# A change to a kernel

A Trainium2 kernel in Tile. Each change is traced through the code before it is run; then its result is given, and at the end why.

## The inputs

From the reference program:

~~~python
D_MODEL = 1024
BATCH = 1
SEQ = 256
DEPTH = 2
DEC_BATCH = 1
DEC_SEQ = 512
PAST_LEN = 128
M_HEADS = 4
M_QK_DIM = 256
M_V_DIM = 256
M_CHUNK = 128
M_IN = 2 * M_HEADS * M_QK_DIM + 2 * M_HEADS * M_V_DIM + 4 * M_HEADS
A_HEADS = 16
A_KV_HEADS = 4
A_GROUP = A_HEADS // A_KV_HEADS
A_HEAD_DIM = 64
WINDOW = 128
A_BLOCK = 128
A_SPAN = A_BLOCK + 2 * WINDOW
A_IN = A_HEADS * A_HEAD_DIM + 2 * A_KV_HEADS * A_HEAD_DIM
NUM_BUCKETS = 32
MAX_DISTANCE = 128
D_FF = 2816
CONV_WIDTH = 3
EPS = 1e-6
N_MIXERS = 2
N_MLSTM_LAYERS = (DEPTH + 1) // 2
N_ATTN_LAYERS = DEPTH // 2
kernel_name = 'hybrid_mlstm_swa_convffn_encoder'
_drawn_inputs = setup_inputs
def setup_inputs(seed: int = 0) -> dict:
    key = jax.random.key(seed)
    ks = jax.random.split(key, 24)
    nrm = lambda k, shape, s: jax.random.normal(k, shape, jnp.float32) * s
    d = D_MODEL
    ig_bias = nrm(ks[6], (N_MLSTM_LAYERS, 2, 1, M_HEADS), 0.1)
    f_bias = 3.0 + 3.0 * jax.random.uniform(ks[7], (N_MLSTM_LAYERS, 2, 1, M_HEADS), jnp.float32)
    b_gate = jnp.concatenate([ig_bias, f_bias], axis=2).reshape(N_MLSTM_LAYERS, 4 * M_HEADS)
    return {
        'x_prompt': nrm(ks[0], (BATCH, SEQ, d), 1.0),
        'x_sample': nrm(ks[1], (DEC_BATCH, DEC_SEQ, d), 1.0),
        'c_prompt': nrm(ks[2], (BATCH, d), 1.0),
        'c_sample': nrm(ks[3], (DEC_BATCH, d), 1.0),
        'adaln_w': nrm(ks[4], (DEPTH, d, 6 * d), 0.5 * d ** -0.5),
        'adaln_b': nrm(ks[5], (DEPTH, 6 * d), 0.02),
        'norm_g': 1.0 + nrm(ks[8], (DEPTH, 2, d), 0.05),
        'mlstm_w_in': nrm(ks[9], (N_MLSTM_LAYERS, d, M_IN), d ** -0.5),
        'mlstm_b_gate': b_gate,
        'mlstm_head_g': 1.0 + nrm(ks[10], (N_MLSTM_LAYERS, M_HEADS, M_V_DIM), 0.05),
        'mlstm_w_out': nrm(ks[11], (N_MLSTM_LAYERS, M_HEADS * M_V_DIM, d), (M_HEADS * M_V_DIM) ** -0.5),
        'attn_w_in': nrm(ks[12], (N_ATTN_LAYERS, d, A_IN), d ** -0.5),
        'attn_sink': nrm(ks[13], (N_ATTN_LAYERS, A_HEADS), 0.5),
        'attn_w_out': nrm(ks[14], (N_ATTN_LAYERS, A_HEADS * A_HEAD_DIM, d), (A_HEADS * A_HEAD_DIM) ** -0.5),
        'rel_bias': nrm(ks[15], (NUM_BUCKETS, A_HEADS), 0.5),
        'ffn_w_up': nrm(ks[16], (DEPTH, d, 2 * D_FF), d ** -0.5),
        'ffn_conv_w': nrm(ks[17], (DEPTH, CONV_WIDTH, 2 * D_FF), CONV_WIDTH ** -0.5),
        'ffn_conv_b': nrm(ks[18], (DEPTH, 2 * D_FF), 0.02),
        'ffn_w_down': nrm(ks[19], (DEPTH, D_FF, d), D_FF ** -0.5),
        'final_g': 1.0 + nrm(ks[20], (d,), 0.05),
    }
def setup_inputs(seed=0):
    import zlib
    import numpy as np
    out = dict(_drawn_inputs(seed))
    spreads = {}
    factors = {'mlstm_head_g': 6.641, 'attn_sink': 40.988, 'rel_bias': 2.807, 'ffn_conv_b': 7.192}
    for name, (base, spread) in spreads.items():
        noise = np.random.default_rng([zlib.crc32(name.encode()), seed]).standard_normal(out[name].shape)
        drawn = base * np.exp(spread * noise) if base else spread * noise
        out[name] = __import__('jax').numpy.asarray(drawn.astype(out[name].dtype))
    for name, factor in factors.items():
        out[name] = (out[name] * factor).astype(out[name].dtype)
    return out
~~~

## The kernel

This version passes the check below. Parts that the changes do not touch are left out, as marked.

~~~python
from contextlib import ExitStack, contextmanager
import numpy as np
import concourse.bacc as bacc
import concourse.bass as bass
import concourse.tile as tile
from concourse import mybir
from concourse.bass_utils import run_bass_kernel_spmd
F32 = mybir.dt.float32
R = mybir.dt.float32r
AF = mybir.ActivationFunctionType
ALU = mybir.AluOpType
P = 128
D = 1024
KC = D // P
T = 768
SEQS = ((256, 768), (0, 256))
SAMPLE, PROMPT = (256, 768, 0), (0, 256, 1)
RANGES = ((256, 512, 0), (512, 768, 0), PROMPT)
H = T // 2
HALVES = ((0, H, None), (H, T, None))
GAP = 4
TG = T + GAP
DEPTH = 2
FF = 2816
FC = FF // P
NPART = FC // 2
EPS = 1e-6
LAG = 3
GROUP = 3
AHEAD = 6
HELD = float("inf")
BIG = 1.0e30
WINDOW = 128
NG = 0
AB = NG + 32
CW = AB + 96
CB = CW + 264
HG = CB + 88
FG = HG + 8
SK = FG + 8
BG = SK + 16
CT = BG + 2
NCST = CT + 16
ID = 0
MF = ID + P
MB = MF + P
OH = MB + P
NKC = OH + 512
U_MIN = 0
U_MOUT = 16
U_AIN = 20
U_AOUT = 26
U_FFN = 30
N_UNITS = U_FFN + DEPTH * NPART * 3
PAIRED = (0, 4, 1, 5, 2, 6, 3, 7)
def col(t):
    return t + (GAP if t >= 256 else 0)
def pieces(c0, c1):
    return [(max(c0, s0), min(c1, s1), q) for q, (s0, s1) in enumerate(SEQS) if max(c0, s0) < min(c1, s1)]
class Norm:
    def __init__(self, net, xt, rng, apply, on_pe=2, last=False, adds=None):
        self.net, self.xt, self.rng, self.apply = net, xt, rng, apply
        self.adds = adds or net.nc.gpsimd
        self.n = rng[1] - rng[0]
        self.sums = []
        self.on_pe = on_pe
        self.last = last
    def x(self, c):
        return self.xt[c // 4][:, c % 4, self.rng[0] : self.rng[1]]
    def square(self, c):
        net = self.net
        sq = net.tmp([P, self.n])
        net.nc.scalar.activation(sq, self.x(c), AF.Square)
        self.sums.append(sq)
        if 2 <= len(self.sums) and self.count < KC - self.on_pe:
            acc = self.sums[0]
            self.adds.tensor_tensor(acc, acc, self.sums.pop(), ALU.add)
        self.count += 1
    count = 0
    def stages(self):
# ... lines 81 to 87 left out
        r = net.nt.tile([P, nb], F32, tag="nr", name=net.nm("nr"), bufs=3)
# ... lines 89 to 96 left out
        for b in range(nb):
            net.mm(pr[:, b * P : (b + 1) * P], r[:, b : b + 1].to_broadcast([P, P]), net.ident, True, True)
        yield from self.apply(self.x, pr, self.rng)
    def run(self):
        for c in range(KC):
            self.square(c)
        for _ in self.stages():
            pass
class Net:
    def __init__(self, tc, ctx, io):
        self.tc, self.nc, self.io = tc, tc.nc, io
        pool = lambda n, **k: ctx.enter_context(tc.tile_pool(name=n, bufs=1, **k))
        self.cp = pool("consts")
        self.hp = pool("acts")
        self.stg = pool("stage")
        self.big = pool("big")
        self.nt = pool("normtmp")
# ... lines 114 to 120 left out
    def start(self, rng, gen):
        self.pend.append([next(gen), rng, gen])
    def tick(self, us):
        for p in list(self.pend):
            if p[0] is not HELD:
                p[0] -= us
            if p[0] <= 0:
                p[0] = next(p[2], None)
                if p[0] is None:
                    self.pend.remove(p)
    def advance(self, rng, until=None):
        for p in list(self.pend):
            while p[1] == rng and p[0] != until:
                p[0] = next(p[2], None)
                if p[0] is None:
                    self.pend.remove(p)
                if until is None:
                    break
    def take(self, rng):
        (p,) = [p for p in self.pend if p[1] == rng]
        self.pend.remove(p)
        return p[2]
    def ready(self, rng):
        for p in list(self.pend):
            if p[1][0] < rng[1] and rng[0] < p[1][1]:
                for _ in p[2]:
                    pass
                self.pend.remove(p)
    def nm(self, s):
        self.n += 1
        return f"{s}_{self.n}"
    @contextmanager
    def banks(self, fixed):
        with self.tc.tile_pool(name="ps", bufs=1, space=bass.MemoryType.PSUM) as self.pb:
            self.bank = [self.pb.tile([P, 512], F32, name=self.nm("ps")) for _ in range(4)] if fixed else None
            yield
    def ps(self):
        if self.bank is None:
            return self.pb.tile([P, 512], F32, tag="ps", name=self.nm("ps"), bufs=4)
        self.turn += 1
        return self.bank[self.turn % 4]
    def pa(self):
        return self.psp.tile([P, 512], F32, tag="pa", name=self.nm("pa"), bufs=4)
    def slab(self, shape, dt=F32):
        return self.big.tile(shape, dt, tag="slab", name=self.nm("slab"), bufs=6)
    def tmp(self, shape, dt=F32):
        return self.nt.tile(shape, dt, tag="nt", name=self.nm("nt"), bufs=8)
    def cst(self, col, n=1):
        return self.cstt[:, col : col + n]
    def mm(self, out, lhsT, rhs, start, stop):
        self.nc.tensor.matmul(out, lhsT, rhs, start=start, stop=stop)
    def fp_copy_split(self, hi, lo, src, scale=None):
        nc = self.nc
        if scale is None:
            nc.scalar.copy(hi, src)
            return nc.vector.tensor_tensor(lo, src, hi.bitcast(F32), ALU.subtract)
        else:
            nc.scalar.activation(hi, src, AF.Copy, scale=scale)
            return nc.vector.scalar_tensor_tensor(lo, src, scale, hi.bitcast(F32), ALU.mult, ALU.subtract)
    def raw(self, src):
        t = self.stg.tile([P, 1024], F32, tag="raw", name=self.nm("raw"), bufs=5)
        self.nc.sync.dma_start(t, src)
        return t
    def load(self, u, h):
        return self.raw(self.io["w"][u, :, h * 1024 : (h + 1) * 1024])
    def split(self, src):
        hi = self.stg.tile([P, 1024], R, tag="whi", name=self.nm("whi"), bufs=3)
        lo = self.stg.tile([P, 1024], R, tag="wlo", name=self.nm("wlo"), bufs=3)
        self.fp_copy_split(hi, lo, src)
        return hi, lo
    def halves(self, u):
        for h in range(2):
            yield h, self.early.pop((u, h), None) or self.split(self.load(u, h))
    def prefetch(self, u):
        for h in range(2):
            self.early[u, h] = self.split(self.load(u, h))
    def step(self, gen, n=1):
        for _ in range(n):
            next(gen, None)
    def gemmT(self, w, q, act=None):
        for o in self.gemmT_steps(w, q, act):
            pass
        self.tick((5.2, 2.6)[q])
        return o
    def gemmT_steps(self, w, q, act=None):
        s0, s1 = SEQS[q]
        wh, wl = (t.rearrange("p (k m) -> p k m", k=KC) for t in w)
        ps = self.ps()
        o = ps[:, : s1 - s0]
        for k in range(KC):
            if act is None:
                ah, al = self.hh[:, k, s0:s1], self.hl[:, k, s0:s1]
            else:
                ah, al = act(k, s0, s1)
            self.mm(o, wh[:, k], ah, k == 0, False)
            self.mm(o, wh[:, k], al, False, False)
            self.mm(o, wl[:, k], ah, False, k == KC - 1)
            yield o
    def window(self, items):
        bank = {}
        for rng in RANGES:
            self.ready(rng)
            c0, c1, q = rng
            s0, s1 = SEQS[q]
            for i, (w, consume) in enumerate(items):
                if (i, q) not in bank:
                    bank[i, q] = self.pa() if q else self.ps()
                wh, wl = (t.rearrange("p (k m) -> p k m", k=KC) for t in w)
                o = bank[i, q][:, c0 - s0 : c1 - s0]
                for k in range(KC):
                    ah, al = self.hh[:, k, c0:c1], self.hl[:, k, c0:c1]
                    self.mm(o, wh[:, k], ah, k == 0, False)
                    self.mm(o, wh[:, k], al, False, False)
                    self.mm(o, wl[:, k], ah, False, k == KC - 1)
                self.tick(2.6)
                if c1 == s1:
                    consume(q, bank[i, q][:, : s1 - s0])
    def gemmN(self, u, evac):
        ws = []
        for _, (hi, lo) in self.halves(u):
            ws.append((hi.rearrange("p (k m) -> p k m", k=4), lo.rearrange("p (k m) -> p k m", k=4)))
        for t in range(T // P):
            ps = self.ps()
            o = ps[:, :256]
            for k in range(KC):
                wh, wl = ws[k // 4]
                ah, al = self.hh[:, k, t * P : (t + 1) * P], self.hl[:, k, t * P : (t + 1) * P]
                self.mm(o, ah, wh[:, k % 4], k == 0, False)
                self.mm(o, al, wh[:, k % 4], False, False)
                self.mm(o, ah, wl[:, k % 4], False, k == KC - 1)
            evac(t, o)
    def setup(self):
        nc, io, cp = self.nc, self.io, self.cp
        self.cstt = cp.tile([P, NCST], F32, name="cstt")
        nc.sync.dma_start(self.cstt, io["cst"])
        self.kct = cp.tile([P, 3 * P], F32, name="kct")
        nc.sync.dma_start(self.kct[:, :P], io["kc"][:, :P])
        self.ident = self.kct[:, ID : ID + P]
        self.ones = cp.tile([P, P], F32, name="ones")
        nc.vector.memset(self.ones, 1.0)
        self.inv = cp.tile([P, 2], F32, name="inv")
        nc.vector.memset(self.inv, 1.0 / D)
        self.mhalf = cp.tile([P, 8], F32, name="mhalf")
        nc.vector.memset(self.mhalf, -0.5)
        self.silc = cp.tile([P, KC, 32], F32, name="silc")
        nc.vector.memset(self.silc, 0.0)
        nc.scalar.activation(
            self.silc[:, :, 0:2], self.cst(CT, 16).rearrange("p (k s) -> p k s", s=2), AF.Silu
        )
        self.mod = [cp.tile([P, 48, 2], F32, name=f"mod{l}") for l in range(DEPTH)]
        self.gain = [[cp.tile([P, KC, 2], F32, name=f"gain{l}{i}") for i in range(2)] for l in range(DEPTH)]
        self.zh = self.hp.tile([P, 4, 4, H], R, name="zh")
        self.zl = self.hp.tile([P, 4, 4, H], R, name="zl")
        flat = lambda z: z.rearrange("p a b c -> p (a b c)").rearrange("p (k t) -> p k t", k=KC)
        self.hh, self.hl = flat(self.zh), flat(self.zl)
    def load_x(self, src, ranges=RANGES, xt=None):
        xt = xt or [self.slab([P, 4, T]) for _ in range(2)]
        for c0, c1, _ in ranges:
            for i in range(2):
                self.nc.sync.dma_start(xt[i][:, :, c0:c1], src[:, 4 * i : 4 * i + 4, c0:c1])
        return xt
    def save_x(self, xt, dst, rng):
        c0, c1, _ = rng
        for i in range(2):
            self.nc.sync.dma_start(dst[:, 4 * i : 4 * i + 4, c0:c1], xt[i][:, :, c0:c1])
    def adaln(self, l, th):
        nc = self.nc
        hold = None
        def fetch(i):
            nonlocal hold
            k, h = divmod(i, 2)
            c0 = th * 2048 + h * 1024
            src = self.io["adaln_w"][l, k * P : (k + 1) * P, c0 : c0 + 1024]
            if k < 2:
                return self.raw(src)
            z = (i - 4) % 3
            if z == 0:
                hold = self.slab([P, 3, 1024])
            nc.sync.dma_start(hold[:, z], src)
            return hold[:, z]
        ps = self.ps()
        for i in range(2 * KC):
            k, h = divmod(i, 2)
            cur = fetch(i)
            for g in range(2):
                r0 = 32 * (2 * h + g)
                self.mm(
                    ps[r0 : r0 + 32, :], self.silc[:, k, :], cur[:, g * 512 : (g + 1) * 512], k == 0, k == KC - 1
                )
            if i < 2 * KC - 1 and h:
                yield
        sb = self.stg.tile([P, 2, 256], F32, tag="raw", name=self.nm("sb"), bufs=5)
        sb = [sb[:, z] for z in range(2)]
        nc.vector.tensor_copy(sb[0], ps[:, :256])
        nc.scalar.copy(sb[1], ps[:, 256:])
        pt = self.ps()
        for b in range(4):
            nc.tensor.transpose(
                pt[:, b * P : (b + 1) * P], sb[b // 2][:, (b % 2) * P : (b % 2 + 1) * P], self.ident
            )
        src = pt.rearrange("p (b g s) -> p g b s", b=4, g=4)[:, :, :, 0:2]
        dst = self.mod[l][:, th * 16 : (th + 1) * 16, :].rearrange("p (g b) s -> p g b s", g=4)
        ab = self.cst(AB + 48 * l + 16 * th, 16).rearrange("p (g b) -> p g b", g=4)
        for s in range(2):
            nc.vector.tensor_tensor(dst[:, :, :, s], src[:, :, :, s], ab, ALU.add)
        if th == 0:
            for s in range(2):
                nc.vector.scalar_tensor_tensor(
                    self.gain[l][0][:, :, s],
                    self.mod[l][:, 8:16, s],
                    1.0,
                    self.cst(NG + 16 * l, 8),
                    ALU.add,
                    ALU.mult,
                )
        yield
    def adaln_g(self, l, grp):
        nc = self.nc
        fetch = lambda k: self.raw(
            self.io["adaln_w"][l, k * P : (k + 1) * P, grp * 1024 : (grp + 1) * 1024]
        )
        part = [fetch(0), fetch(1)]
        yield
        ps = self.ps()
        for k in range(0, KC, 2):
            with self.tc.manual_schedule(engines={mybir.EngineType.PE}):
                for z in (1, 0):
                    for g in range(4):
                        self.mm(
                            ps[32 * g : 32 * g + 32, :256], self.silc[:, k + z, :],
                            part[z][:, g * 256 : (g + 1) * 256], k + 1 - z == 0, k + 1 - z == KC - 1,
                        )
            if k < KC - 2:
                part = [fetch(k + 2), fetch(k + 3)]
                yield
                yield
        sb = self.stg.tile([P, 2, P], F32, tag="raw", name=self.nm("sb"), bufs=5)
        nc.vector.tensor_copy(sb[:, 0], ps[:, :P])
        nc.scalar.copy(sb[:, 1], ps[:, P : 2 * P])
        pt = self.ps()[:, : 2 * P]
        for b in range(2):
            nc.tensor.transpose(pt[:, b * P : (b + 1) * P], sb[:, b], self.ident)
        src = pt.rearrange("p (b g s) -> p g b s", b=2, g=4)
        dst = self.mod[l][:, grp * 8 : (grp + 1) * 8, :].rearrange("p (g b) s -> p g b s", g=4)
        ab = self.cst(AB + 48 * l + 8 * grp, 8).rearrange("p (g b) -> p g b", g=4)
        for s in range(2):
            nc.vector.tensor_tensor(dst[:, :, :, s], src[:, :, :, s], ab, ALU.add)
        i = {1: 0, 4: 1}.get(grp)
        if i is not None:
            for s in range(2):
                nc.vector.scalar_tensor_tensor(
                    self.gain[l][i][:, :, s], self.mod[l][:, grp * 8 : (grp + 1) * 8, s], 1.0,
                    self.cst(NG + (2 * l + i) * 8, 8), ALU.add, ALU.mult,
                )
        yield
    def adaln_v(self, l, pool):
        nc = self.nc
        stt = nc.vector.scalar_tensor_tensor
        rows = [(grp, k) for grp in range(6) for k in range(KC)]
        fetch = lambda grp, k: self.raw(
            self.io["adaln_w"][l, k * P : (k + 1) * P, grp * 1024 : (grp + 1) * 1024]
        )
        raw = fetch(*rows[0])
        yield
        for grp, k in rows:
            if k == 0:
                acc = pool.tile([P, 2, 1024], F32, tag="ada", name=self.nm("ada"), bufs=1)
            row = raw
            if (grp, k) != rows[-1]:
                raw = fetch(*rows[grp * KC + k + 1])
            for s in range(2):
                w = self.silc[:, k, s : s + 1]
                if k == 0:
                    nc.vector.tensor_scalar(acc[:, s], row, w, None, ALU.mult)
                else:
                    stt(acc[:, s], row, w, acc[:, s], ALU.mult, ALU.add)
            if k < KC - 1:
                yield
                continue
            ps = self.ps()
            for s in range(2):
                for b in range(2):
                    r0 = 32 * (2 * s + b)
                    self.mm(ps[r0 : r0 + 32, :], self.ones[:, :32], acc[:, s, b * 512 : (b + 1) * 512], True, True)
            sb = self.stg.tile([P, 2, 256], F32, tag="raw", name=self.nm("sb"), bufs=5)
            sb = [sb[:, z] for z in range(2)]
            nc.vector.tensor_copy(sb[0], ps[:, :256])
            nc.scalar.copy(sb[1], ps[:, 256:])
            pt = self.ps()
            for t in range(4):
                nc.tensor.transpose(
                    pt[:, t * P : (t + 1) * P], sb[t // 2][:, (t % 2) * P : (t % 2 + 1) * P], self.ident
                )
            src = pt.rearrange("p (t g s) -> p g t s", t=4, g=4)[:, :, :, 0]
            ab = self.cst(AB + 48 * l + 8 * grp, 8).rearrange("p (b t) -> p b t", b=2)
            dst = self.mod[l][:, grp * 8 : (grp + 1) * 8, :].rearrange("p (b t) s -> p b t s", b=2)
            for s in range(2):
                nc.vector.tensor_tensor(dst[:, :, :, s], src[:, 2 * s : 2 * s + 2], ab, ALU.add)
            i = {1: 0, 4: 1}.get(grp)
            if i is not None:
                for s in range(2):
                    stt(
                        self.gain[l][i][:, :, s], self.mod[l][:, grp * 8 : (grp + 1) * 8, s], 1.0,
                        self.cst(NG + (2 * l + i) * 8, 8), ALU.add, ALU.mult,
                    )
            yield
    def modulated(self, l, i):
        nc = self.nc
        def apply(x, pr, rng):
            c0, c1, q = rng
            for c in range(KC):
                t = self.tmp([P, c1 - c0])
                sh = self.mod[l][:, 24 * i + c, q : q + 1]
                nc.vector.scalar_tensor_tensor(t, x(c), self.gain[l][i][:, c, q : q + 1], pr, ALU.mult, ALU.mult)
                hi, lo = self.hh[:, c, c0:c1], self.hl[:, c, c0:c1]
                nc.scalar.activation(hi, t, AF.Identity, bias=sh)
                nc.vector.scalar_tensor_tensor(lo, t, sh, hi.bitcast(F32), ALU.add, ALU.subtract)
            return ()
        return apply
    def scaled(self, x, pr, rng):
        for c in range(KC):
            self.nc.vector.tensor_tensor(x(c), x(c), pr, ALU.mult)
        return ()
    def modulate(self, xt, rng, l, i):
        c0, c1, q = rng
        for c in range(KC):
            x = xt[c // 4][:, c % 4, c0:c1]
            self.nc.vector.tensor_scalar(
                x, x, self.gain[l][i][:, c, q : q + 1], self.mod[l][:, 24 * i + c, q : q + 1], ALU.mult, ALU.add
            )
            self.fp_copy_split(self.hh[:, c, c0:c1], self.hl[:, c, c0:c1], x)
    def output(self, x, pr, rng):
        nc = self.nc
        side = self.tmp([P, rng[1] - rng[0]])
        nc.scalar.copy(side, pr)
        for c in range(KC):
            if c in (2, 5, 7):
                nc.scalar.activation(x(c), x(c), AF.Copy, scale=self.cst(FG + c))
                nc.gpsimd.tensor_tensor(x(c), x(c), side, ALU.mult)
            else:
                nc.vector.scalar_tensor_tensor(x(c), x(c), self.cst(FG + c), pr, ALU.mult, ALU.mult)
            self.nc.sync.dma_start(self.io["y"][:, c, rng[0] : rng[1]], x(c))
            if c % 2:
                yield 1.3
    def resid(self, xt, o, l, gc, c, rng):
        c0, c1, q = rng
        x = xt[c // 4][:, c % 4, c0:c1]
        self.nc.vector.scalar_tensor_tensor(x, o, self.mod[l][:, gc + c, q : q + 1], x, ALU.mult, ALU.add)
    def out_proj(self, u0, act, xt, l, apply):
        def tiles():
            kept = []
            for u in range(4):
                for h, w in self.halves(u0 + u):
                    kept.append(w)
                    yield 0, 2 * u + h, w
            for c in (5, 6, 7):
                yield 1, c, kept[c]
            yield 1, 4, self.split(self.load(u0 + 2, 0))
            for u in range(2):
                for h, w in self.halves(u0 + u):
                    yield 1, 2 * u + h, w
        norms = [Norm(self, xt, half, apply, last=True, adds=self.nc.vector) for half in HALVES]
        self.turn = 1
        for i, (z, c, w) in enumerate(tiles()):
            if i in (KC, 2 * KC - 1):
                yield
            c0, c1, _ = HALVES[z]
            o = self.ps()[:, : c1 - c0]
            self.product(o, w, act, c0, c1)
            self.tick(4.2)
            for p0, p1, q in pieces(c0, c1):
                self.resid(xt, o[:, p0 - c0 : p1 - c0], l, 16, c, (p0, p1, q))
            norms[z].square(c)
            if i % KC == KC - 1:
                self.start(HALVES[z], norms[z].stages())
    def product(self, o, w, act, c0, c1):
        wh, wl = (t.rearrange("p (k m) -> p k m", k=KC) for t in w)
        for k in range(KC):
            if act is None:
                ah, al = self.hh[:, k, c0:c1], self.hl[:, k, c0:c1]
            else:
                ah, al = act(k, c0, c1)
            self.mm(o, wh[:, k], ah, k == 0, False)
            self.mm(o, wh[:, k], al, False, False)
            self.mm(o, wl[:, k], ah, False, k == KC - 1)
    def mlstm(self, pool, gw, xt):
        nc, io = self.nc, self.io
        T6 = T // P
        G = 36
        A = self.slab([P, 4, T])
        B = self.slab([P, 4, T])
        gi, gf, ex, lf = (A[0:G, j] for j in range(4))
        F, a, M, z = (B[0:G, j] for j in range(4))
        nc.vector.memset(B[0:G], 0.0)
        def gates(q, o):
            s0, s1 = SEQS[q]
            nc.scalar.activation(gi[:, s0:s1], o[0:G], AF.Identity, bias=self.cstt[0:G, BG : BG + 1])
            nc.scalar.activation(gf[:, s0:s1], o[64 : 64 + G], AF.Identity, bias=self.cstt[0:G, BG + 1 : BG + 2])
        def keep(t, i, c):
            def evac(q, o):
                s0, s1 = SEQS[q]
                self.fp_copy_split(t[:, 0, c, s0:s1], t[:, 1, c, s0:s1], o, (1.0 / 16.0, None)[i])
            return evac
        qt0 = self.slab([P, 2, 2, T], R)
        ws = [(gw, gates)] + [(w, keep(qt0, 0, c)) for c, w in self.halves(U_MIN)]
        self.load_x(io["x"], RANGES[2:], xt)
        nc.sync.dma_start(self.kct[:, P:], io["kc"][:, P : 3 * P])
        norm = Norm(self, xt, PROMPT, self.modulated(0, 0), KC)
        for c in range(KC):
            norm.square(c)
        self.start(PROMPT, norm.stages())
        self.window(ws)
        nc.scalar.preload_act_table_set("natural_log_exp_and_others")
        nc.scalar.activation(ex, gf, AF.Abs)
        nc.scalar.activation(ex, ex, AF.Exp, scale=-1.0)
        nc.scalar.activation(ex, ex, AF.Ln, bias=self.ones[0:G, 0:1])
        nc.vector.tensor_scalar(lf, gf, 0.0, None, ALU.min)
        nc.vector.tensor_tensor(lf, lf, ex, ALU.subtract)
        scan = nc.vector.tensor_tensor_scan
        for s0, s1 in SEQS:
            scan(F[0:4, s0:s1], lf[0:4, s0:s1], z[0:4, s0:s1], 0.0, ALU.add, ALU.add)
            b = slice(s0, s1)
            scan(F[32:36, b][:, ::-1], lf[32:36, b][:, ::-1], z[32:36, b], 0.0, ALU.add, ALU.add)
        nc.vector.tensor_tensor(a, gi, F, ALU.subtract)
        for s0, s1 in SEQS:
            b = slice(s0, s1)
            scan(M[0:4, b], a[0:4, b], z[0:4, b], 0.0, ALU.max, ALU.add)
            scan(M[32:36, b][:, ::-1], a[32:36, b][:, ::-1], z[32:36, b], 0.0, ALU.max, ALU.add)
        md = self.dp.tile([G, T], F32, name="mrows")
        nc.sync.dma_start(md, M)
        aT = pool.tile([P, T6, G], F32, name="aT")
        eT = pool.tile([P, T6, G], F32, name="eT")
        def columns(src, dst):
            pt = self.pa()[:, : T6 * G]
            for t in range(T6):
                nc.tensor.transpose(pt[:, t * G : (t + 1) * G], src[:, t * P : (t + 1) * P], self.ident[0:G, 0:G])
            nc.vector.tensor_copy(dst, pt.rearrange("p (t g) -> p t g", g=G))
        hsT = [self.slab([P, 4, T]) for _ in range(2)]
        for h in range(4):
            mb = self.slab([P, 4, T])
            for d in range(2):
                r = d * 32 + h
                nc.sync.dma_start(mb[:, d], md[r : r + 1, :].to_broadcast([P, T]))
                mask = self.kct[:, (MF, MB)[d] : (MF, MB)[d] + P]
                nc.gpsimd.tensor_tensor(
                    mb[:, 2 + d].rearrange("p (t c) -> p t c", t=T6),
                    mb[:, d].rearrange("p (t c) -> p t c", t=T6),
                    mask.unsqueeze(1).to_broadcast([P, T6, P]),
                    ALU.add,
                )
            qk = []
            for i in range(2):
                if h == 0 and i == 0:
                    qk.append(qt0)
                    continue
                t = self.slab([P, 2, 2, T], R)
                for c, w in self.halves(U_MIN + 3 * h + i):
                    for q in range(2):
                        keep(t, i, c)(q, self.gemmT(w, q))
                        if h and (q <= c or h > 1):
                            self.step(self.fill)
                    if h:
                        self.step(self.fillp)
                qk.append(t)
            qt, kt = qk
            def values():
                v = self.slab([P, 2, T6, 258], R)
                nc.vector.memset(v[:, 0, :, 256:258].bitcast(F32), 1.0)
                nc.vector.memset(v[:, 1, :, 256:258].bitcast(F32), 0.0)
                def evac(t, o):
                    self.fp_copy_split(v[:, 0, t, :256], v[:, 1, t, :256], o)
                    if t % 2 == 0:
                        self.step(self.fill)
                    elif h:
                        self.step(self.fillp)
                self.gemmN(U_MIN + 3 * h + 2, evac)
                return v
            if h == 0:
                v = values()
                columns(a, aT)
            pts = {}
            for q, (s0, s1) in enumerate(SEQS):
                n = (s1 - s0) // P
                for j in range(n):
                    kj = s0 // P + j
                    ks = slice(kj * P, (kj + 1) * P)
                    S = self.pa()[:, : s1 - s0]
# ... lines 608 to 613 left out
                    E = pool.tile([P, 640], F32, tag="E", name=self.nm("E"), bufs=2)
# ... lines 615 to 625 left out
                    if q == 0:
                        t = [pool.tile([P, 640], R, tag="PT", name=self.nm("PT"), bufs=8) for _ in range(2)]
# ... lines 628 to 630 left out
                    else:
                        for d, cols in ((0, slice(nb, w)), (1, slice(0, nb))):
                            m = cols.stop - cols.start
                            pts[q, j, d] = [self.tmp([P, m], R) for _ in range(2)]
                            self.fp_copy_split(*pts[q, j, d], E[:, cols])
            if h:
# ... lines 637 to 642 left out
            ss = pool.tile([P, T6], F32, tag="ss", name=self.nm("ss"), bufs=2)
            for q, (s0, s1) in enumerate(SEQS):
# ... lines 645 to 647 left out
                for i in range(n):
                    ti = s0 // P + i
                    hs = pool.tile([P, 256], F32, tag="hs", name=self.nm("hs"), bufs=4)
                    hq.append(hs)
                    dn = pool.tile([P, 2], F32, tag="dn", name=self.nm("dn"), bufs=4)
# ... lines 653 to 670 left out
                    sq = pool.tile([P, 256], F32, tag="sq", name=self.nm("sq"), bufs=1)
# ... lines 672 to 689 left out
        for u in range(4):
            for c, w in self.halves(U_MIN + 12 + u):
                ch = 2 * u + c
                for q, (s0, s1) in enumerate(SEQS):
                    o = self.gemmT(w, q)
                    self.step(self.fill)
                    sg = pool.tile([P, s1 - s0], F32, tag="E", name=self.nm("sg"), bufs=2)
# ... lines 697 to 700 left out
    def swa(self, pool):
        nc, io = self.nc, self.io
        oh = pool.tile([33, 512], F32, tag="t", name="oh", bufs=4)
        nc.sync.dma_start(oh, io["kc"][0:33, OH : OH + 512])
        rb = pool.tile([33, 16], F32, name="rb")
        nc.vector.memset(rb[32:33], 1.0)
        nc.sync.dma_start(rb[0:32], io["rel_bias"])
        def halves2(o, hh, ll, p0):
            src = o[p0 : p0 + 64]
            for b in (p0, 64 - p0):
                nc.scalar.copy(hh[b : b + 64], src)
            for b in (p0, 64 - p0):
                nc.vector.tensor_tensor(ll[b : b + 64], src, hh[p0 : p0 + 64].bitcast(F32), ALU.subtract)
        kk = [self.slab([P, 2, 2, T], R) for _ in range(2)]
        def keys(c):
            def evac(q, o):
                s0, s1 = SEQS[q]
                for e in range(2):
                    halves2(o, kk[c][:, e, 0, s0:s1], kk[c][:, e, 1, s0:s1], 64 * e)
            return evac
# ... lines 721 to 725 left out
            def evac(q, o):
                s0, s1 = SEQS[q]
                for e in range(2):
                    src = o[64 * e : 64 * e + 64]
                    hi = qt[64 * e : 64 * e + 64, 2 * c + e, s0:s1]
                    lo = qt[64 - 64 * e : 128 - 64 * e, 2 * c + e, s0:s1]
                    nc.scalar.activation(hi, src, AF.Copy, scale=0.125)
                    nc.vector.scalar_tensor_tensor(lo, src, 0.125, hi.bitcast(F32), ALU.mult, ALU.subtract)
# ... lines 734 to 738 left out
        pb = self.pa()[0:16]
        self.mm(pb, rb, oh, True, True)
        bs = pool.tile([16, 512], F32, tag="t", name="bs", bufs=4)
        nc.scalar.copy(bs, pb)
        bd = self.dp.tile([16, 512], F32, name="brow")
        nc.sync.dma_start(bd, bs)
        v = pool.tile([P, T // P, 256], F32, name="vn")
        self.gemmN(U_AIN + 1, lambda t, o: nc.scalar.copy(v[:, t], o))
        att = [self.slab([P, 4, T]) for _ in range(2)]
        def weights():
            yield next(rest)[1]
            for u in range(1, 4):
                for _, w in self.halves(U_AIN + 2 + u):
                    yield w
        def project():
            ws = weights()
            nxt = next(ws)
            for j in range(1, 8):
                w, nxt = nxt, next(ws, None)
                evac = queries(j // 2, j % 2)
                for q in range(2):
                    for o in self.gemmT_steps(w, q):
                        yield
                    evac(q, o)
        def pack(c):
            for s0, s1 in SEQS:
                self.fp_copy_split(self.hh[:, c, s0:s1], self.hl[:, c, s0:s1], att[c // 4][:, c % 4, s0:s1])
# ... lines 766 to 780 left out
        def scores(b):
            j, kv = b.j, b.j // 2
            if j not in bias:
                bias[j] = []
                for e in range(2):
                    bt = pool.tile([P, 384], F32, tag="bt", name=self.nm("bt"), bufs=3)
# ... lines 787 to 794 left out
            K = b.K
            b.t = t = pool.tile([P, 2, 384], F32, tag="t", name=self.nm("t"), bufs=4)
            st = pool.tile([P, 8], F32, tag="st", name=self.nm("st"), bufs=6)
            rm, mx, sm, rd = (st[:, 2 * z : 2 * z + 2] for z in range(4))
            for e in range(2):
                S = self.pa()[:, :K]
# ... lines 801 to 820 left out
        def flip(b):
            b.pt = pool.tile([P, 2, 384], F32, tag="pt", name=self.nm("pt"), bufs=5)
            for e in range(2):
                pp = self.pa()[:, : b.K]
                for kb in range(b.nk):
                    ks = slice(kb * P, (kb + 1) * P)
                    nc.tensor.transpose(pp[:, ks], b.t[:, e, ks], self.ident)
                if e:
                    nc.vector.tensor_copy(b.pt[:, e, : b.K], pp)
                else:
                    nc.scalar.copy(b.pt[:, e, : b.K], pp)
        def values(b):
            j, kv = b.j, b.j // 2
            if b.i == 0:
                po[j, b.q] = self.ps()
            o = po[j, b.q]
            for kb in range(b.nk):
# ... lines 838 to 849 left out
        packed = done = 0
        with self.tc.manual_schedule(engines={mybir.EngineType.PE}):
            for x in range(nb + LAG + 1):
                while done < min(113, AHEAD + (x + 1) * (113 - AHEAD) // 40):
# ... lines 854 to 868 left out
    def quarter(self, i):
        y = lambda z: z.rearrange("p j k t -> p (j k) t")
        if i < 2:
            return [[y(z)[:, 4 * i + k] for k in range(4)] for z in (self.yh, self.yl)]
        if i < 6:
            return [[y(z)[:, 4 * i - 8 + k] for k in range(4)] for z in (self.zh, self.zl)]
        return self.b22
    def combined(self, l, i, pool):
        nc = self.nc
        one = lambda dt: pool.tile([P, H], dt, tag="bq", name=self.nm("bq"), bufs=8)
        full = {}
        def put(j, k, src):
            hi, lo = self.quarter(j)
            return self.fp_copy_split(hi[k], lo[k], src)
        def modulate(b, c, x, pr, rng):
            c0, c1, _ = rng
            for p0, p1, q in pieces(c0, c1):
                s = slice(p0 - c0, p1 - c0)
                sh = self.mod[l][:, 24 * i + c, q : q + 1]
                nc.vector.scalar_tensor_tensor(
                    b[:, s], x(c)[:, s], self.gain[l][i][:, c, q : q + 1], pr[:, s], ALU.mult, ALU.mult
                )
                nc.scalar.activation(b[:, s], b[:, s], AF.Identity, bias=sh)
        def apply(x, pr, rng):
# ... lines 893 to 902 left out
            dsh = pool.tile([P, 4], F32, name="dsh")
# ... lines 904 to 906 left out
            def scale(c):
                stt(held[:, c], x(c), self.gain[l][i][:, c, q : q + 1], pr, ALU.mult, ALU.mult)
            late = []
            def put_late(j, k, src):
                hi, lo = self.quarter(j)
                nc.scalar.copy(hi[k], src)
                flush()
                late.append((lo[k], src, hi[k].bitcast(F32)))
            def flush():
                while late:
                    nc.vector.tensor_tensor(*late.pop(), ALU.subtract)
# ... lines 918 to 949 left out
    def quarters(self, o, w, j, start, low=None):
        hi, lo = self.quarter(j)
        wh, wl = (t.rearrange("p (k m) -> p k m", k=4) for t in w)
        mm = self.nc.tensor.matmul
        for k in range(4):
            mm(o, wh[:, k], hi[k], start=start and k == 0, stop=False, skip_group_check=True)
            mm(o, wh[:, k], lo[k], start=False, stop=False, skip_group_check=True)
            if not low:
                mm(o, wl[:, k], hi[k], start=False, stop=k == 3, skip_group_check=True)
        if low:
            low()
            for k in range(4):
                mm(o, wl[:, k], hi[k], start=False, stop=k == 3, skip_group_check=True)
        self.tick(2.1)
    def evict(self, r, o):
        for p0, p1, _ in pieces(0, H):
            self.nc.scalar.copy(r[:, col(p0) : col(p0) + p1 - p0], o[:, p0:p1])
    def outset(self, o, w, r1):
        part = lambda i: [t[:, 512 * i : 512 * (i + 1)] for t in w]
        self.quarters(o, part(0), self.B11, True)
        self.nc.scalar.copy(r1[:, col(H) :], o)
        yield
        self.quarters(o, part(1), self.B21, False)
        self.evict(r1, o)
    def pair(self, pool, u, bank, rows, rest=False, behind=None):
# ... lines 975 to 984 left out
        s1h, s1l = (pool.tile([P, 512], R, tag=t, name=self.nm(t), bufs=1) for t in ("s1h", "s1l"))
        part = lambda w, i: [t[:, 512 * i : 512 * (i + 1)] for t in w]
        fork = r1[:, col(H) :]
        if not rest:
            fork = a = bank(0)
            self.quarters(a, part(wa, 0), self.B11, True)
        self.fp_copy_split(s1h, s1l, q[2])
        tt(q[2], q[3], q[0], ALU.subtract)
# ... lines 993 to 995 left out
        nc.scalar.copy(b, fork)
        p5 = self.tmp([P, H])
        def fifth():
            self.quarters(e, (s1h, s1l), self.T1, True)
            nc.scalar.copy(p5, e)
        if not rest:
# ... lines 1002 to 1005 left out
        if behind:
            with self.tc.issue_after(fork.ins):
                behind()
        if rest:
# ... lines 1010 to 1013 left out
        self.quarters(d, part(wb, 0), self.T3, False)
        u3 = self.tmp([P, H])
        nc.scalar.copy(u3, d)
        self.quarters(b, part(wc, 1), self.B22, False)
# ... lines 1018 to 1034 left out
    def head(self, u0, last_tile, pool, urows, mark, early):
# ... lines 1036 to 1040 left out
        s1 = [
            [pool.tile([P, 512], R, tag=t, name=self.nm(t), bufs=1) for t in ("s1h", "s1l")],
# ... lines 1043 to 1055 left out
        def sums(i):
            tt = nc.vector.tensor_tensor
            s2, s4, s1_, a22 = q[i]
            tt(s1_, s1_, a22, ALU.add)
            nc.scalar.copy(s1[i][0], s1_)
            tt(s2, s1_, s2, ALU.subtract)
            tt(s4, s4, s2, ALU.subtract)
            tt(s1[i][1], s1_, s1[i][0].bitcast(F32), ALU.subtract)
            tt(s1_, a22, s2, ALU.subtract)
        def split(src, to=None):
            hi, lo = to or (self.stg.tile([P, 1024], R, tag=t, name=self.nm(t), bufs=3) for t in ("whi", "wlo"))
            nc.scalar.copy(hi, src)
            return (hi, lo), lambda: nc.vector.tensor_tensor(lo, src, hi.bitcast(F32), ALU.subtract)
        tt = nc.vector.tensor_tensor
        p5, u3 = ([self.tmp([P, H]) for _ in range(2)] for _ in range(2))
        wa[0] = self.split(ra[0])
        sums(0)
        wc[0] = self.split(ra[0])
        for _ in last_tile:
# ... lines 1075 to 1102 left out
        step()
        self.quarters(banks[0][0], s1[0], self.T1, True)
        step()
        nc.scalar.copy(p5[0], banks[0][0])
# ... lines 1107 to 1112 left out
        fork(1)
        self.quarters(banks[1][0], s1[1], self.T1, True)
        step(2)
        nc.scalar.copy(p5[1], banks[1][0])
# ... lines 1117 to 1146 left out
    def ffn(self, l, xt, pool, last_tile, apply, keep=None):
# ... lines 1148 to 1155 left out
        def conv(u, y, ch):
            cb = self.cst(CB + l * 44 + ch)
            w = lambda tap: self.cst(CW + (l * 44 + ch) * 3 + tap)
            nc.scalar.activation(y, u, AF.Identity, bias=cb, scale=w(1))
            stt = nc.vector.scalar_tensor_tensor
            stt(y[:, 1:], u[:, :-1], w(0), y[:, 1:], ALU.mult, ALU.add)
            stt(y[:, :-1], u[:, 1:], w(2), y[:, :-1], ALU.mult, ALU.add)
        held = []
        def silu(yrow):
            for j in range(2):
                nc.scalar.activation(yrow[:, j], yrow[:, j], AF.Silu)
        def product(yrow, g):
            for j in range(2):
                y = yrow[:, 2 + j]
                nc.gpsimd.tensor_tensor(y, y, yrow[:, j], ALU.mult)
                self.fp_copy_split(g[:, 0, j], g[:, 1, j], y)
        def up(p):
            urow = urows[0] if p == 0 else urows[1]
            fixed = lambda i: self.bank[i][:, :H]
            if p == 0:
                eng = mybir.EngineType
                self.ready(HALVES[0])
                with self.tc.manual_schedule(engines={eng.PE, eng.Activation, eng.DVE}):
                    behind[:] = self.head(u0, last_tile, pool, urows, mark, early)
            yrow = self.slab([P, 4, TG])
            g = self.slab([P, 2, 2, TG], R)
            for i in range(2):
                if p:
                    rows = [urow[:, 2 * i + j] for j in range(2)]
                    with ExitStack() as order:
                        for ins in behind[2 * i :] if p == 1 else ():
                            order.enter_context(self.tc.issue_after(ins))
# ... lines 1188 to 1200 left out
        def mark(t):
            hi, _ = self.quarter(self.B11)
            self.mm(t, hi[0][:, :P], hi[0], True, True)
        def down(p, g):
            ws = (w for _, w in self.halves(u0 + 3 * p + 2))
            chunk = lambda w, i: [t[:, 512 * i : 512 * (i + 1)] for t in w]
            def tile(w, c, rng):
                s0, s1, _ = rng
                o = self.pa()[:, : s1 - s0]
                cs = slice(c % 4 * P, (c % 4 + 1) * P)
                for i in range(2):
                    wh, wl = chunk(w, i)
                    gh, gl = (g[:, z, i, col(s0) : col(s0) + s1 - s0] for z in range(2))
                    self.mm(o, wh[:, cs], gh, i == 0, False)
                    self.mm(o, wh[:, cs], gl, False, False)
                    self.mm(o, wl[:, cs], gh, False, i == 1)
                self.resid(xt, o, l, 40, c, rng)
# ... lines 1218 to 1241 left out
    def run(self):
        tc = self.tc
        self.setup()
        with self.banks(False), tc.tile_pool(name="mlstm", bufs=1) as pool:
            act = self.first(pool)
        xs = self.dp.tile([P, KC, T], F32, name="xs")
        for l in range(DEPTH):
            if l == 1:
                with self.banks(False), tc.tile_pool(name="swa", bufs=1) as pool:
                    act = self.swa(pool)
            with self.banks(True), tc.tile_pool(name="ffn", bufs=1) as pool:
                self.yh = pool.tile([P, 2, 4, H], R, name="yh")
                self.yl = pool.tile([P, 2, 4, H], R, name="yl")
# ... lines 1255 to 1261 left out
    def first(self, pool):
        x = self.io["x"]
        xt = self.load_x(x, RANGES[:1])
        ada = self.adaln(0, 0)
# ... lines 1266 to 1270 left out
        Norm(self, xt, RANGES[1], self.scaled).run()
        self.graw = self.raw(self.io["wg"])
        steps(2)
        gates = self.split(self.graw)
        for rng in RANGES[:2]:
            self.modulate(xt, rng, 0, 0)
        def chain(*gens):
            for g in gens:
                yield from g
# ... lines 1280 to 1282 left out
        for _ in chain(self.fillp, self.fill):
            pass
        return act
def _colpack(a):
    a = a.reshape(a.shape[:-1] + (-1, P))
    return np.moveaxis(a, -1, 0).reshape(P, -1)
def _unit_T(w):
    return w.reshape(KC, P, 2, P).transpose(1, 2, 0, 3).reshape(P, 2048)
def _unit_N(w):
    return w.reshape(KC, P, 256).transpose(1, 0, 2).reshape(P, 2048)
def _unit_D(w):
    return w.reshape(2, P, 2, 512).transpose(1, 2, 0, 3).reshape(P, 2048)
def _buckets():
    out = np.zeros(511, np.int64)
    edges = [8, 12, 16, 23, 32, 46, 64, 91]
    for i in range(511):
        rel = i - 255
        n = abs(rel)
        b = n if n < 8 else 7 + sum(n >= e for e in edges)
        out[i] = b + (16 if rel > 0 else 0)
    return out
def _shape_constants():
    kc = np.zeros((P, NKC), np.float32)
    kc[:, ID : ID + P] = np.eye(P, dtype=np.float32)
    s = np.arange(P)[:, None]
    t = np.arange(P)[None, :]
    kc[:, MF : MF + P] = np.where(s > t, BIG, 0.0)
    kc[:, MB : MB + P] = np.where(s < t, BIG, 0.0)
    b = _buckets()
    kc[b, OH + 510 - np.arange(511)] = 1.0
    rel = 255 - np.arange(511)
    kc[32, OH : OH + 511] = np.where(np.abs(rel) > WINDOW, -BIG, 0.0)
    return kc
# ... lines 1316 to 1367 left out
def build(arr):
    from contextlib import ExitStack
    nc = bacc.Bacc("TRN2", target_bir_lowering=False, num_devices=1, dynamic_dma_scratch_size=1024)
    io = {
        n: nc.dram_tensor(f"in_{n}_dram", a.shape, mybir.dt.from_np(a.dtype), kind="ExternalInput").ap()
        for n, a in arr.items()
    }
    io["y"] = nc.dram_tensor("out_0_dram", (P, KC, T), F32, kind="ExternalOutput").ap()
    with tile.TileContext(nc, schedule_with_timeline_sim=True) as tc, ExitStack() as ctx:
        Net(tc, ctx, io).run()
    return nc
def kernel(**inputs):
    arr = _pack({n: np.asarray(a) for n, a in inputs.items()})
    nc = build(arr)
    r = run_bass_kernel_spmd(nc, [{f"in_{n}_dram": a for n, a in arr.items()}], core_ids=[0])
    y = r.results[0]["out_0_dram"].transpose(1, 0, 2).reshape(D, T).T
    return (
        np.ascontiguousarray(y[0:256]).reshape(1, 256, D),
        np.ascontiguousarray(y[256:768]).reshape(1, 512, D),
    )
~~~

## The check

Each version is built for the chip and then run in the instruction-level simulator with its race detector on. The run must end, and the outputs must be finite and agree with the reference within bounds. A version can fail by a data race, a semaphore race, a deadlock, NaN or inf, wrong values, a read of memory that it has not written, or a refusal by the build. The simulator fills memory that was never written with NaN and refuses most reads of bytes that still belong to an earlier tile. Tile gives a tile its slot at its first write; tiles of one tag take their slots in the order in which the code first writes them, while other ready work may be reordered; a deadlock over slots is found when the kernel is built.

## Change 1, to the kernel above

~~~diff
--- before.py
+++ after.py
@@ -354,7 +354,7 @@
                 part = [fetch(k + 2), fetch(k + 3)]
                 yield
                 yield
-        sb = self.stg.tile([P, 2, P], F32, tag="raw", name=self.nm("sb"), bufs=5)
+        sb = self.tmp([P, 2, P])
         nc.vector.tensor_copy(sb[:, 0], ps[:, :P])
         nc.scalar.copy(sb[:, 1], ps[:, P : 2 * P])
         pt = self.ps()[:, : 2 * P]
@@ -402,8 +402,7 @@
                 for b in range(2):
                     r0 = 32 * (2 * s + b)
                     self.mm(ps[r0 : r0 + 32, :], self.ones[:, :32], acc[:, s, b * 512 : (b + 1) * 512], True, True)
-            sb = self.stg.tile([P, 2, 256], F32, tag="raw", name=self.nm("sb"), bufs=5)
-            sb = [sb[:, z] for z in range(2)]
+            sb = [self.tmp([P, 256]) for _ in range(2)]
             nc.vector.tensor_copy(sb[0], ps[:, :256])
             nc.scalar.copy(sb[1], ps[:, 256:])
             pt = self.ps()
~~~

### Trace

1. Hunks.
 - Hunk 1, `adaln_g`: `sb` moves from pool `stage`, tag `raw` (5 slots), to `self.tmp([P, 2, P])`, pool `normtmp`, tag `nt`, `bufs=8`.
 - Hunk 2, `adaln_v`: one `raw` tile `[P, 2, 256]` becomes two `nt` tiles `[P, 256]`. The indices `sb[0]`, `sb[1]`, `sb[:, 0]` and `sb[t // 2]` keep their meaning.

2. Shapes and operands. `[P, 2, P]` is 1024 bytes per partition, as is `[P, 256]`. The tag already holds `self.tmp([P, H])`, 1536 bytes, so the slot does not grow. Both columns of each `sb` are written by `tensor_copy` and `scalar.copy` before the transposes read them. Column ranges (0..127, 128..255) match the width. VectorE and ScalarE read PSUM and write SBUF, and TensorE reads SBUF, so all operands are legal. No space or unwritten-byte fault arises here.

3. Bytes and races. `mm(ps[r0 : r0 + 32, :], ...)` still writes four 32-row groups before the copies, and `pt` is written by four full transposes. Tile derives the semaphores from these accesses, so the new slots add no unordered access.

4. Who else holds `nt` while a fill generator runs? In `mlstm`, for q == 1, `SEQS[1] = (0, 256)` gives n = 2. The line `pts[q, j, d] = [self.tmp([P, m], R) for _ in range(2)]` runs for j = 0, 1 and d = 0, 1. That makes 2 x 2 x 2 = 8 tiles, exactly the eight slots. They stay in `pts` for the later numerator matmuls (the body of lines 653 to 670 is left out).

5. Does a fill step fall between these writes and their last reads? For h == 0 `v = values()` runs before `pts`. For h >= 1 the block `if h:` follows the `pts` loop. Its body is left out, but v must be made afresh for each head, and `values` contains `elif h: self.step(self.fillp)`, which only has meaning if it is called with h nonzero. So `gemmN` for h = 1, 2, 3 runs with all eight `nt` slots occupied, and its `evac` steps `fill` at t = 0, 2, 4 and `fillp` at t = 1, 3, 5.

6. Can such a step be one that allocates `sb`? The bindings of `fill` and `fillp` (lines 1280 to 1282) are left out, so both are counted.
 - Visible `fill` steps: h = 0 gives 3 (1-3). h = 1 gives 6 in the projections (4-9) and 3 in values (10-12). h = 2 gives 8 (13-20) and 3 (21-23). h = 3 gives 8 (24-31) and 3 (32-34). The last loop gives 16, total 50.
 - `adaln_v` has one opening yield and then 48. Its group ends, where `sb` is taken, are steps 9, 17, 25, 33, 41 and 49. The 49 steps fit the 50 of `fill`. Step 33 is h = 3, t = 2, inside values. Steps 9, 17 and 25 fall in projections, where the previous head's `pts` can drain.
 - `adaln_g` ends at steps 8, 16, 24 and so on; `fillp` has 7 visible steps per head from h = 1 and possibly unseen ones. It can hit the same window, though this is less certain.

7. Following step 33. `self.ones` matmuls fill `ps`. `nc.vector.tensor_copy(sb[0], ps[:, :256])` is the first write of `sb[0]` and needs an `nt` slot, which needs a q = 1 `pts` tile released. `pt = self.ps()` comes next, and its first write is the transpose of `sb`.

8. Could the `pts` tiles be released anyway, since prompt values t = 0, 1 are already evacuated? The consuming loop runs `for q, (s0, s1) in enumerate(SEQS)`, so q = 0 comes first. The backward direction of its first block needs keys up to t = 5, hence v at t = 3, 4, 5. The q = 1 tiles of `pa` come after the q = 0 ones of the same tag, so they cannot overtake.

9. Can t = 3 proceed past the stalled copy? `gemmN` takes `ps = self.ps()` per t. With `banks(False)` this is tag `ps`, and first writes in a tag keep code order. The tile for t = 3 comes after `pt`. The cycle is: `sb` waits for `pts` release; `pts` waits for the q = 0 outputs and v[3..5]; v[3] waits for its `ps` tile; that waits for `pt`; `pt` waits for `sb`. Reordering of ready work does not open it, for every link is data or tag order.

10. Was this cycle closed before? With `sb` in `raw`, its slots free through readers such as `split`, the `adaln_g` matmuls and the `adaln_v` row products, none of which needs `pts`. The tag change is what closes the loop.

11. Other places. `modulated`, `Norm.square` and `output` do not depend on `sb` in a loop seen here. The final drain in `first` comes after all `pts` reads.

12. Weighing. Values, bounds and operands are sound. The met fault is the slot cycle while eight `pts` tiles fill `nt`. What remains uncertain is the unseen offset of the generators. A group end in one of three values windows is forecast, so the build should report a deadlock over slots.

Verdict before the run: it deadlocks (chance of passing: 13 in 100).

### Result

The version deadlocked.

~~~text
DeadlockException: Deadlock detected!
Tile nt_516_3611 (needed by I-3613, InstTensorCopy from kernel.py::406) is waiting for a slot of tag 'nt' of pool 'normtmp' (bufs=8); all of that tag's slots are held by nt_493_3473, nt_494_3474, nt_495_3477, nt_496_3478, nt_499_3494, nt_500_3495, nt_501_3498, nt_502_3499.
Tile whi_530_3735 (needed by I-3737, InstTensorCopy from kernel.py::175) is waiting for a slot of tag 'whi' of pool 'stage' (bufs=3); all of that tag's slots are held by whi_505_3507, whi_508_3513, whi_527_3729.
Tile raw_606_4227 (needed by I-4228, InstDMACopy from kernel.py::182) is waiting for a slot of tag 'raw' of pool 'stage' (bufs=5); all of that tag's slots are held by raw_529_3733, raw_583_4060, raw_592_4134, raw_596_4165, raw_604_4218.
Tile ada_603_4217 (needed by I-4220, InstTensorScalarPtr from kernel.py::394) is waiting for a slot of tag 'ada' of pool 'mlstm' (bufs=1); all of that tag's slots are held by ada_523_3695.
If the tiles on a line above must be live at the same time, raise bufs= for their tag or give some of them another tag.
  line 1380, in kernel: nc = build(arr)
  line 1375, in build: with tile.TileContext(nc, schedule_with_timeline_sim=True) as tc, ExitStack() as ctx:
~~~

## Trying a fix

Steps 4 to 9 found it. Line 406 is the `adaln_v` copy; `nt_516` is `sb[0]`, and `nt_493` to `nt_502` are the eight `pts` tiles. One repair is a scratch slot independent of this head's `pts` readers; `adaln_g` has the same slip. Tag `E` fits without new space.

~~~diff
--- before.py
+++ after.py
@@ -355,5 +355,5 @@
                 yield
                 yield
-        sb = self.tmp([P, 2, P])
+        sb = self.mpool.tile([P, 2, P], F32, tag="E", name=self.nm("sb"), bufs=2)
         nc.vector.tensor_copy(sb[:, 0], ps[:, :P])
         nc.scalar.copy(sb[:, 1], ps[:, P : 2 * P])
@@ -403,5 +403,6 @@
                     r0 = 32 * (2 * s + b)
                     self.mm(ps[r0 : r0 + 32, :], self.ones[:, :32], acc[:, s, b * 512 : (b + 1) * 512], True, True)
-            sb = [self.tmp([P, 256]) for _ in range(2)]
+            sb = pool.tile([P, 2, 256], F32, tag="E", name=self.nm("sb"), bufs=2)
+            sb = [sb[:, z] for z in range(2)]
             nc.vector.tensor_copy(sb[0], ps[:, :256])
             nc.scalar.copy(sb[1], ps[:, 256:])
@@ -1260,4 +1261,5 @@
             self.ready(rng)
     def first(self, pool):
+        self.mpool = pool
         x = self.io["x"]
         xt = self.load_x(x, RANGES[:1])
~~~

Both `sb` tiles stay out of `raw` and no longer wait on `pts` readers. An `E` tile is released once its own split is done, before the head's values are needed, and `sg` is short-lived. The slot stays at 640 floats, so no space is added. The risk is in left-out lines: `adaln_g` or `adaln_v` used outside the `mlstm` pool, or an `E` tile kept longer than seen. Both appear unlikely. Chance of passing: 85 in 100.

The patched version passed the check.

The pass confirms that the stall goes once both `sb` tiles leave `nt`; the patched version was not run on a chip. It cures the fault and keeps `sb` out of `raw`, but now shares the two `E` slots with the scores. "no longer wait on `pts` readers" is too wide: an `E` split can wait for the previous head's. `E` lifetimes and `adaln_g` callers were guessed from left-out lines; the `adaln_g` hunk is not proven alone.

## Why change 1 failed

The deciding rule, that first writes of a tag keep code order and a slot cycle is found at build, is the check's own statement; the message bears out that the cycle is found at build, and it does not print the `ps` order. Before the change `sb` stood in `raw`, where the tiles written ahead of it do not need this head's `pts` to be released, so the generator's step could finish inside `gemmN`.

On a chip. The build stops while the instructions are being ordered, so no program exists and nothing reaches a chip.

The trace in hindsight. Steps 4, 7 and 9 decided it, and they hold. Recounted: 3+6+3+8+3+8+3+16 = 50 visible `fill` steps, 49 in `adaln_v`, group ends at 9, 17, 25, 33, 41, 49.

Steps 5, 6 and 8 rested on left-out lines: the call of `values()` for h above 0, the binding of `fill`, the numerator body. The message settles that `adaln_v` is the blocked generator and that eight `nt` tiles are held. The tile numbers suit a group end at t = 2 of a `gemmN`, as step 7 forecast; the head is not shown. Whether `adaln_g` alone would stall was not run, since the patched version moves both `sb` tiles together.

To carry over. When a scratch tile of an interleaved generator moves to another tag, count that tag's long-lived tiles at every point where the generator is stepped. Then check whether their release needs work that is queued, through a shared tag such as `ps`, behind the generator's own next tile.
